# A change to a kernel

A Trainium2 kernel in raw Bass. Each change is traced through the code before it is run; then its result is given, and at the end why.

## The inputs

From the reference program:

~~~python
D_MODEL = 1024
BATCH = 1
SEQ = 512
DEPTH = 1
DEC_BATCH = 8
DEC_SEQ = 4
PAST_LEN = 256
PAGE_SIZE = 128
HEAD_DIM = 64
N_HEADS = 12
ATTN_WIDTH = N_HEADS * HEAD_DIM
CONV_CH = D_MODEL - ATTN_WIDTH
CONV_GROUPS = CONV_CH // HEAD_DIM
CONV_WIDTH = 31
IN_COLS = 3 * ATTN_WIDTH + 2 * CONV_CH
DILATIONS = ((128, 1), (512, 4), (2048, 16))
MAX_WINDOW = 2048
BAND_BLOCK = 128
ROPE_THETA = 10000.0
ATTN_SCALE = HEAD_DIM ** -0.5
NEG_INF = -1e30
N_KEYS = 128
N_EXPERTS = N_KEYS * N_KEYS
PEER_HEADS = 8
PEER_TOPK = 16
D_QUERY = 256
HALF_Q = D_QUERY // 2
PEER_CHUNK = 256
RMS_EPS = 1e-6
LN_EPS = 1e-5
kernel_name = 'hymba_conformer_dilated_peer_step'
_drawn_inputs = setup_inputs
def setup_inputs(seed: int = 0) -> dict:
    key = jax.random.key(seed)
    ks = jax.random.split(key, 20)
    w_buf = min(MAX_WINDOW, PAST_LEN)
    def nrm(k, shape, s):
        return s * jax.random.normal(k, shape, jnp.float32)
    return {
        'x_prompt': nrm(ks[0], (BATCH, SEQ, D_MODEL), 1.0),
        'x_sample': nrm(ks[1], (DEC_BATCH, DEC_SEQ, D_MODEL), 1.0),
        'cache_k': nrm(ks[2], (DEPTH, DEC_BATCH, w_buf, N_HEADS, HEAD_DIM), 1.0),
        'cache_v': nrm(ks[3], (DEPTH, DEC_BATCH, w_buf, N_HEADS, HEAD_DIM), 1.0),
        'state_conv': nrm(ks[4], (DEPTH, DEC_BATCH, CONV_WIDTH - 1, CONV_CH), 0.5),
        'norm1_g': 1.0 + nrm(ks[5], (DEPTH, D_MODEL), 0.01),
        'w_in': nrm(ks[6], (DEPTH, D_MODEL, IN_COLS), D_MODEL ** -0.5),
        'conv_w': nrm(ks[7], (DEPTH, CONV_WIDTH, CONV_CH), CONV_WIDTH ** -0.5),
        'conv_b': nrm(ks[8], (DEPTH, CONV_CH), 0.01),
        'conv_ln_g': 1.0 + nrm(ks[9], (DEPTH, CONV_CH), 0.01),
        'conv_ln_b': nrm(ks[10], (DEPTH, CONV_CH), 0.01),
        'w_out': nrm(ks[11], (DEPTH, D_MODEL, D_MODEL), D_MODEL ** -0.5),
        'norm2_g': 1.0 + nrm(ks[12], (DEPTH, D_MODEL), 0.01),
        'w_query': nrm(ks[13], (DEPTH, D_MODEL, PEER_HEADS * D_QUERY), D_MODEL ** -0.5),
        'sub_keys1': nrm(ks[14], (DEPTH, N_KEYS, HALF_Q), HALF_Q ** -0.5),
        'sub_keys2': nrm(ks[15], (DEPTH, N_KEYS, HALF_Q), HALF_Q ** -0.5),
        'expert_u': nrm(ks[16], (DEPTH, N_EXPERTS, D_MODEL), D_MODEL ** -0.5),
        'expert_v': nrm(ks[17], (DEPTH, N_EXPERTS, D_MODEL), 0.5),
        'final_g': 1.0 + nrm(ks[18], (D_MODEL,), 0.01),
    }
def setup_inputs(seed=0):
    import zlib
    import numpy as np
    out = dict(_drawn_inputs(seed))
    spreads = {}
    factors = {'norm1_g': 3.192,
     'conv_ln_g': 71.48,
     'conv_ln_b': 69.843,
     'final_g': 190.852,
     'conv_b': 4.051,
     'norm2_g': 22.762}
    for name, (base, spread) in spreads.items():
        noise = np.random.default_rng([zlib.crc32(name.encode()), seed]).standard_normal(out[name].shape)
        drawn = base * np.exp(spread * noise) if base else spread * noise
        out[name] = __import__('jax').numpy.asarray(drawn.astype(out[name].dtype))
    for name, factor in factors.items():
        out[name] = (out[name] * factor).astype(out[name].dtype)
    return out
~~~

## The kernel

This version passes the check below. Parts that the changes do not touch are left out, as marked.

~~~python
from contextlib import ExitStack
import numpy as np
import concourse.bass as bass
from concourse import mybir
F32 = mybir.dt.float32
F32R = mybir.dt.float32r
BF16 = mybir.dt.bfloat16
U32 = mybir.dt.uint32
ALU = mybir.AluOpType
ACT = mybir.ActivationFunctionType
AX_X = mybir.AxisListType.X
P = 128
D = 1024
KT = D // P
SEQ = 512
DEC_B, DEC_T = 8, 4
NS = DEC_B * DEC_T
T = SEQ + NS
HT = T // 2
TILES = 5
ROWS = [P] * 4 + [NS]
HD, NH = 64, 12
# ... lines 23 to 26 left out
PAST = 256
# ... lines 28 to 30 left out
GROUP = 4
HALF = PAIRS // 2
HALF_W = HALF * P
# ... lines 34 to 38 left out
PH, TOPK, NK = 8, 16, 128
SLOTS = PH * TOPK
# ... lines 41 to 43 left out
CG = 4
PARTS, GROUPS = 8, 4
NG = PARTS * GROUPS
DT = T - P
GT = 4
GB = 32
NB = DT // GB
TB = 8
BATCHES = DT // TB
SPLIT_AT = BATCHES - 5
HOTS = 3
KEPT = 2
# ... lines 56 to 59 left out
EARLY = RING = 32
LEAD = EARLY // (CG * GROUPS)
IN_HEADS = {0: 1, 1: 2, 2: 2, 3: 2, 4: 2, 5: 2, 6: 2, 7: 9}
EARLY_BUFS = 4
IN_GATES = EARLY - sum(IN_HEADS.values())
# ... lines 65 to 102 left out
def rope_tables():
# ... lines 104 to 107 left out
    pos[4, :NS] = PAST + np.tile(np.arange(DEC_T, dtype=np.float32), DEC_B)
# ... lines 109 to 138 left out
class Region:
# ... lines 140 to 147 left out
    def pair(self, name, name_r, shape):
        low = self.nc.alloc_sbuf_tensor_at(name_r, shape, F32R, offset=self.at)
# ... lines 150 to 154 left out
DUOS = ((9, 10), (0, 3), (1, 4), (2, 5), (6, 7), (8,))
# ... lines 156 to 171 left out
def project(nc, d, s):
    with ExitStack() as ctx:
# ... lines 174 to 201 left out
        turn_ps = [ctx.enter_context(nc.psum_tensor(f"turn{b}", [P, 512], F32)) for b in range(3)]
# ... lines 203 to 220 left out
        ident, qT, kT, v, gp, gs, catT = s.ident, s.qT, s.kT, s.v, s.gp, s.gs, s.catT
        y, cw, cb = s.y, s.cw, s.cb
        def of_duo(x, b, *more):
            first = place_of(DUOS[b][0])
            return x[(slice(None), slice(first, first + len(DUOS[b])), *more)]
        @block.sync
        def _(sp):
# ... lines 228 to 239 left out
            sp.dma_start(ident[:], d.ident).then_inc(ident_in, 16)
            for i in range(4):
                sp.dma_start(xtok[i][:], d.x[i * P:(i + 1) * P]).then_inc(xtok_in[i], 16)
            for z in range(4):
                sp.dma_start(xtok[4][32 * z:32 * z + NS], d.x[SEQ:T]).then_inc(xtok_in[4], 16)
# ... lines 245 to 252 left out
            def store(b, i):
# ... lines 254 to 259 left out
                if b == 0 and i >= 3:
# ... lines 261 to 263 left out
                    else:
                        sp.dma_start(d.out_cs[:, TAPS - 1 - DEC_T:], g[0:NS, 0]).then_inc(g_stored, 16)
# ... lines 266 to 354 left out
        def _(dve):
# ... lines 356 to 410 left out
            def gate(i):
# ... lines 412 to 416 left out
            def take(b, i):
                f, r = TURNED.index((b, i)), ROWS[i]
                dve.wait_ge(turned, f + 1)
                src = turn_ps[f % 3][:, 0:4 * r].rearrange("p (j t) -> p j t", t=r)
# ... lines 421 to 460 left out
        def _(pe):
            def turn(b, i):
# ... lines 463 to 466 left out
                if b:
                    e = ROTATED.index((b, i))
                    pe.wait_ge(roped, e + 1)
                    src = qkr[0:r, e % 3]
                else:
                    pe.wait_ge(g_ready, i + 1)
                    src = g[0:r, i % 2]
# ... lines 474 to 513 left out
def mix(nc, d, s):
    first = [(i, h) for h in range(NH) for i in (3, 0)]
# ... lines 516 to 531 left out
    RING, DEEP = 2, 4
# ... lines 533 to 538 left out
    with ExitStack() as ctx:
# ... lines 540 to 562 left out
        o_ps = [ctx.enter_context(nc.psum_tensor(f"o_ps{b}", [P, 512], F32)) for b in range(2)]
        c_ps = ctx.enter_context(nc.psum_tensor("c_ps", [P, 512], F32))
# ... lines 565 to 578 left out
        ident, qT, kT, v, gp, gs, catT = s.ident, s.qT, s.kT, s.v, s.gp, s.gs, s.catT
# ... lines 580 to 599 left out
        def _(pool):
# ... lines 601 to 603 left out
            for j in range(PAIRS):
                for hh in range(2):
                    a, r0 = 64 * hh, 8 * (j % HALF) + 4 * hh
                    src = (catT if hh else qT)[a:a + 64, j, SEQ:T]
                    nc.gpsimd.tensor_copy(qbd[a:a + 64, :, j, :, r0:r0 + DEC_T],
                                          src.rearrange("p (b g t) -> p b g t", g=GROUP, t=DEC_T)).then_inc(qbd_ready, 1)
# ... lines 610 to 702 left out
        def _(act):
# ... lines 704 to 708 left out
            def copy(u):
# ... lines 710 to 715 left out
                else:
                    nc.scalar.copy(prT[:, u % DEEP, 0:PAST], t_ps[u % 2][:, 0:PAST])
                    nc.scalar.copy(prT[0:NS, u % DEEP, PAST:PAST + P], t_ps[u % 2][0:NS, PAST:PAST + P]).then_inc(copied, 1)
# ... lines 719 to 732 left out
        def _(dve):
# ... lines 734 to 750 left out
            def norm(u):
# ... lines 752 to 754 left out
                if not sample(u):
                    if h == 0 and i in (1, 2):
                        dve.wait_ge(c_turned, turn_number("heads", {2: 3, 1: 0}[i], 1) + 1)
                    out, src = attn[:, int(i < 2), h * HD:(h + 1) * HD], o_ps[u % 2][:, h % 2 * HD:(h % 2 + 1) * HD]
                else:
                    if h >= 2:
                        dve.wait_ge(c_turned, turn_number("sample", h - 2) + 1)
                    out, src = attn_s[:, h % 2], o_ps[u % 2][:, 0:HALF_W]
                nc.vector.tensor_scalar(out, src, rden[:, u:u + 1], None, ALU.mult).then_inc(normed, 1)
# ... lines 764 to 784 left out
            def take_sample(b):
                for hh in range(2):
                    a, j = 64 * hh, HALF * (b % 2)
                    src = c_ps[a:a + 64, 0:HALF * (P + 8)].rearrange("p (j x) -> p j x", x=P + 8)
                    src = src[:, :, 4 * hh:4 * hh + P].rearrange("p j (g y) -> p j g y", g=GROUP)[:, :, :, 0:DEC_T]
# ... lines 790 to 802 left out
            def norm_y(step, i):
# ... lines 804 to 809 left out
                if step == 1:
                    dve.wait_ge(stats, i + 2)
                    nc.vector.bn_aggr(mv[0:r, i], st[0:r, i]).then_inc(aggr, 1)
                    if i == TILES - 1:
                        dve.wait_ge(aggr, TILES)
                        nc.vector.tensor_scalar(lr[:, 0:4], mv[:, 0:4, 1], LN_EPS, None, ALU.add)
                        nc.vector.tensor_scalar(lr[0:NS, 4:5], mv[0:NS, 4, 1:2], LN_EPS, None, ALU.add
# ... lines 817 to 829 left out
            def gate_y(i):
                r = ROWS[i]
                dve.wait_ge(sig_ready, i + 1)
                nc.vector.tensor_tensor(yn[0:r, i], yn[0:r, i], ysig[0:r, i], ALU.mult).then_inc(gated, 1)
            for t in range(U + 9):
# ... lines 835 to 842 left out
                for n, (at, what, args) in enumerate(turns):
# ... lines 844 to 854 left out
def route(nc, d, s):
    with ExitStack() as ctx:
        base = Region(nc, -(-nc.sbuf_base // 32) * 32, GEL_AT)
        e1T, e2T, wT = (base(n, [P, T]) for n in ("e1T", "e2T", "wT"))
        h0 = base("h0", [P, D])
        row_f, w0 = base("row_f", [P, SLOTS]), base("w0", [P, SLOTS])
        iota_f = base("iota_f", [P, NK])
        h_high = base("h_high", [P, KT, DT], F32R)
        at = base.at
        h2T = base("h2T", [P, KT, T])
        h_low = nc.alloc_sbuf_tensor_at("h_low", [P, KT, T], F32R, offset=at)
        gel = nc.alloc_sbuf_tensor_at("gel", [P, RING, DT], F32, offset=GEL_AT)
# ... lines 867 to 872 left out
        u, u_low = u_region.pair("u", "u_low", [P, 2, KT, P])
        u_high = u_region("u_high", [P, 2, KT, P], F32R)
# ... lines 875 to 882 left out
        keysT = sb("keysT", [P, 2, NK])
        qh = sb("qh", [P, 4, T])
        sc = sb("sc", [P, 2, TILES, 2, NK])
# ... lines 886 to 897 left out
        tops = sb("tops", [P, TILES, PH, TOPK])
        ef = sb("ef", [P, 2, TILES, PH, TOPK])
        gsum = sb("gsum", [P, TILES, PH])
        shift = sb("shift", [P, TILES, PH, TOPK])
        banks = [ctx.enter_context(nc.psum_tensor(f"bank{b}", [P, 512], F32)) for b in range(8)]
        sb = Region(nc, u_region.at, GEL_AT)
        gate = sb("gate", [P, 2, NB, CG, GB])
        staged = nc.alloc_sbuf_tensor_at("staged", [P, 2, NK, GB], F32, offset=sb.at)
        v_at = sb.at
        vv, v_low = sb.pair("vv", "v_low", [P, 2, CG, VC])
        v_high = sb("v_high", [P, 2, CG, VC], F32R)
        rows = sb("rows", [P, ROW_BUFS, D])
        assert v_at + 2 * NK * GB * 4 <= sb.at
        making = Region(nc, sb.at, GEL_AT)
        count = making("count", [P, NK, 2], BF16)
        e1b, e2b = (making(n, [P, DT], BF16) for n in ("e1b", "e2b"))
        hot = making("hot", [P, HOTS, TB, NK])
        placed = making("placed", [P, HOTS, TB, NK])
        hot_b = making("hot_b", [P, 2, TB // 2, NK, 2], BF16)
        here = making("here", [P, TB // 2, NK, 2], BF16)
        p_high = sb("p_high", [P, 2 * CG, DT], F32R)
        p_low = sb("p_low", [P, 2 * CG, DT], F32R)
# ... lines 920 to 924 left out
        assert (TILES + 1) * D <= RING // 2 * DT
        back = nc.alloc_sbuf_tensor_at("x1_back", [P, TILES, D], F32, offset=GEL_AT)
        gf = nc.alloc_sbuf_tensor_at("gf", [P, D], F32, offset=GEL_AT + TILES * D * 4)
        end_banks = (None, banks[6:8], banks[4:6], banks[0:2], banks[2:4])
        kept_ps, y_ps, a_ps, g_ps = banks[4:4 + KEPT], banks[0:4], banks[6:8], banks[0:4]
        SUMMED = KT - KEPT
        assert SUMMED * GROUPS % 4 == 0
# ... lines 932 to 938 stand in the diff
        rooted, inverted, scaled = sem("rooted"), sem("inverted"), sem("scaled")
        x_turned, h_taken, h0_ready = sem("x_turned"), sem("h_taken"), sem("h0_ready")
        x1_stored = sem("x1_stored")
        q_done, q_taken, s_done, s_taken = sem("q_done"), sem("q_taken"), sem("s_done"), sem("s_taken")
        half_step, cand_ready, top_step = sem("half_step"), sem("cand_ready"), sem("top_step")
        split_ready, hit_ready, picked, decoded = sem("split_ready"), sem("hit_ready"), sem("picked"), sem("decoded")
        shifted, gate_exp, gate_step, gates = sem("shifted"), sem("gate_exp"), sem("gate_step"), sem("gates")
        first_half_done, tops_kept, place_step = sem("first_half_done"), sem("tops_kept"), sem("place_step")
        rows_set = sem("rows_set")
        slot_turned, slot_taken = sem("slot_turned"), sem("slot_taken")
# ... lines 949 to 951 left out
        a_done, acted, gated = sem("a_done"), sem("acted"), sem("gated")
        v_done, y_added = sem("v_done"), sem("y_added")
        hot_ready, g_done, g_taken = sem("hot_ready"), sem("g_done"), sem("g_taken")
        gates_stored = [sem(f"gates_stored{b}") for b in range(2)]
        gate_in = [sem(f"gate_in{b}") for b in range(2)]
        h_rounded, h_split = sem("h_rounded"), sem("h_split")
# ... lines 958 to 961 left out
        keys_made = sem("keys_made")
# ... lines 963 to 972 left out
        ident, catT, yT = s.ident, s.catT, s.yT
        HALVES = 10
        TOPS = 5
        def early_after(n):
            first = sum(IN_HEADS.get(m, 0) for m in range(n))
            return range(first, first + IN_HEADS.get(n, 0))
        def early_with(b):
            return [EARLY - IN_GATES + b] if b < IN_GATES else []
# ... lines 981 to 992 left out
                for gg in range(GROUPS):
                    group(part, gg, 0, 1)
        def steps(part, gg, fetch):
            known = isinstance(part, int)
            share = [fetch // GROUPS] * GROUPS
            if known and part == 0:
# ... lines 999 to 1016 stand in the diff
            return v_in[m % 2], 16 * (VS // 2 * WIDE + g - WIDE + 1)
        def first_row(part):
            return 0 if isinstance(part, int) and part == 0 else FPP * part - (FPP - FETCH[0])
        def ahead(part, gg, c):
            return CG * (GROUPS * part + gg) + c + EARLY
        def slot(part, gg, c):
            at = CG * gg + c
            if isinstance(part, int):
                return gel[:, (CG * GROUPS * part + at) % RING]
            return gel[:, bass.ds(part % 2 * (CG * GROUPS) + at, 1)].rearrange("p o t -> p (o t)")
# ... lines 1027 to 1031 left out
        def _(sp):
            sp.dma_start(x1[:, 0:4], d.x[0:SEQ].rearrange("(i p) n -> p i n", p=P)).then_inc(x_in, 16)
            sp.dma_start(x1[0:NS, 4], d.x[SEQ:T]).then_inc(x_in, 16)
# ... lines 1035 to 1043 left out
            def load_early(q):
                wait(sp, a_done, q - EARLY_BUFS + 1)
                sp.dma_start(early[:, q % EARLY_BUFS], d.uT[q]).then_inc(early_in[q % EARLY_BUFS], 16)
            def load_u(q, par):
                first = isinstance(q, int) and q < EARLY + 2
                sp.wait_ge(a_done, q - EARLY_BUFS + 1 if first else q - 1)
                sp.dma_start(u[:, par], d.uT[bass.ds(q, 1)].rearrange("o p k e -> (o p) k e")).then_inc(u_in[par], 16)
# ... lines 1051 to 1054 left out
            sp.dma_start(d.x1[SEQ:T], x1[0:NS, 4]).then_inc(x1_stored, 16)
# ... lines 1056 to 1059 left out
                load_early(q)
            for n in range(PH):
                if n + 2 < PH:
                    load_query(n + 2)
                for q in early_after(n):
                    load_early(q + EARLY_BUFS)
            for b in range(NB):
# ... lines 1067 to 1087 stand in the diff
                sp.dma_start(piece(part, gg, m)[0], d.v[:, bass.ds(g, 1), :, m * VC:(m + 1) * VC
                                                        ].rearrange("p o c n -> p (o c) n")
                             ).then_inc(piece_in(part, gg, m)[0], 16)
            def load_gates(part, gg):
                g = GROUPS * part + gg
# ... lines 1093 to 1100 stand in the diff
                        load_u(ahead(part, gg, *at), at[0] % 2)
                    if what == "m" and at[0] == 1 and (fetch or (part, gg) != (PARTS - 1, GROUPS - 1)):
                        load_gates(*((part, gg + 1) if gg < GROUPS - 1 else (part + 1, 0)))
                    if what == "w":
                        load_v(*of_group(part, gg, *at))
            run_parts(sp, group)
            for m in range(2, VS):
                load_v(PARTS - 1, GROUPS - 1, m)
            sp.wait_ge(p_split, CG * GROUPS * (PARTS - 1))
            sp.wait_ge(x1_stored, 32)
            sp.dma_start(back[:, 0:4], d.x1[0:SEQ].rearrange("(i p) n -> p i n", p=P)).then_inc(back_in, 16)
            sp.dma_start(back[0:NS, 4], d.x1[SEQ:T]).then_inc(back_in, 16)
            sp.dma_start(gf[:], spread(d.gf, [P, D])).then_inc(back_in, 16)
            for i in range(TILES):
                sp.wait_ge(done, i + 1)
                sp.dma_start(d.out_y[i * P:i * P + ROWS[i]], back[0:ROWS[i], i]).then_inc(stored, 16)
            sp.wait_ge(stored, 16 * TILES)
        @block.tensor
        def _(pe):
            def out_projection(i):
                if i == 4:
                    wait(pe, added, 2 * i - 3)
                    for k in range(KT):
                        for g in range(4):
                            ins = pe.matmul(banks[0][32 * g:32 * g + NS, 0:D // 4], catT[:, k, cols(i)],
# ... lines 1126 to 1128 left out
                for n in range(2):
                    b = 2 * (i % 2) + n
                    wait(pe, added, 2 * i + n - 3)
                    for k in range(KT):
                        ins = pe.matmul(banks[b][0:ROWS[i]], catT[:, k, cols(i)], wo[:, k, n * 512:(n + 1) * 512],
                                        start=(k == 0), stop=(k == KT - 1))
                    ins.then_inc(outed, 1)
            def turn(i):
                r = ROWS[i]
                pe.wait_ge(scaled, i + 1)
                for n in range(2):
                    b = 4 + 2 * (i % 2) + n
                    wait(pe, h_taken, 2 * i + n - 3)
                    for j in range(4):
                        k = 4 * n + j
                        ins = pe.transpose(banks[b][:, j * r:(j + 1) * r], xr[0:r, i % 2, k * P:(k + 1) * P],
                                           ident[0:r, 0:r])
# ... lines 1146 to 1154 left out
            def head(n):
                it, hh = n // 2, n % 2
                for half in range(2):
                    b = 2 * hh + half
                    pe.wait_ge(wq_in[b], 16 * (it + 1))
                    for z in range(2):
                        q = 4 * it + b
                        wait(pe, q_taken, 2 * q + z - 3)
                        for k in range(KT):
                            ins = pe.matmul(banks[2 * half + z][:, 0:HT], wq[:, b, k], h2T[:, k, z * HT:(z + 1) * HT],
# ... lines 1165 to 1170 left out
                for i in range(TILES):
                    u_ = TILES * n + i
                    wait(pe, s_taken, u_ - SBANKS + 1)
                    for half in range(2):
                        ins = pe.matmul(banks[4 + u_ % SBANKS][0:ROWS[i], half * NK:(half + 1) * NK],
                                        qh[:, 2 * hh + half, cols(i)], keysT[:, half], start=True, stop=True)
                    ins.then_inc(s_done, 1)
            def activate_early(q, halves=(0, 1)):
                if 0 in halves:
                    pe.wait_ge(early_in[q % EARLY_BUFS], 16 * (q // EARLY_BUFS + 1))
                    wait(pe, acted, q - 1)
                for k in range(KT // 2 * halves[0], KT // 2 * (halves[-1] + 1)):
                    ins = pe.matmul(a_ps[q % 2][:, 0:DT], early[:, q % EARLY_BUFS, k], h2T[:, k, P:T],
                                    start=(k == 0), stop=(k == KT - 1))
                if 1 in halves:
                    ins.then_inc(a_done, 1)
            def activate(q, par):
                pe.wait_ge(u_split, q - EARLY + 1)
                wait(pe, acted, q - 1)
                if isinstance(q, int) and q == EARLY:
                    pe.wait_ge(h_split, KT)
                for k in range(KT):
                    high, low = h_high[:, k], h_low[:, k, P:T]
                    for n, (x, y) in enumerate(((u_high, high), (u_high, low), (u_low, high))):
# ... lines 1195 to 1215 stand in the diff
                pe.wait_ge(hot_made, n + 1)
                if t % GT == 0:
                    wait(pe, g_taken, bank - GBANKS + 1)
                pe.matmul(g_ps[bank % GBANKS][:, t % GT * NK:(t % GT + 1) * NK], hot[:, n % HOTS, at],
                          placed[:, n % HOTS, at], start=True, stop=True).then_inc(g_done, 1)
                if t % (GB // 2) == GB // 2 - 1:
                    for q in early_with(t // GB):
                        activate_early(q, (t // (GB // 2) % 2,))
            pe.wait_ge(g_taken, DT // GT)
            def weigh(part, gg, m):
# ... lines 1226 to 1229 left out
                if m == 0:
                    pe.wait_ge(p_split, CG * (g + 1))
                if m >= KEPT:
                    wait(pe, y_added, SUMMED * g + m - KEPT - 3)
                known = isinstance(part, int)
                opens = m >= KEPT or known and part == gg == 0
                closes = m >= KEPT or known and (part, gg) == (PARTS - 1, GROUPS - 1)
                out = (y_bank(gg, m) if m >= KEPT else kept_ps[m])[:, 0:DT]
                _, top, rest = piece(part, gg, of)
                for c in range(CG):
                    high = p_high[:, CG * (gg % 2) + c]
                    low = p_low[:, CG * (gg % 2) + c]
                    for n, (x, y) in enumerate(((top, high), (top, low), (rest, high))):
                        ins = pe.matmul(out, x[:, c, at:at + P], y, start=(opens and c == 0 and n == 0),
                                        stop=(closes and c == CG - 1 and n == 2))
                ins.then_inc(v_done, 1)
            def group(part, gg, fetch, phase):
                for what, *at in steps(part, gg, fetch):
# ... lines 1248 to 1252 left out
            def turn_back(i, m):
                if m < KEPT or i == 2:
                    pe.wait_ge(kept_taken, KEPT)
                if m >= KEPT:
                    pe.wait_ge(y_added, SUMMED * (NG - 1) + m - KEPT + 1)
                r = ROWS[i]
                ins = pe.transpose(end_banks[i][m // 4][0:r, m % 4 * P:(m % 4 + 1) * P], yT[:, m, cols(i)], ident[:])
                if m % 4 == 3:
                    ins.then_inc(y_turned, 1)
            for m in range(KT):
                weigh(PARTS - 1, GROUPS - 1, m)
# ... lines 1264 to 1274 left out
        def _(act):
            for i in range(TILES):
                r = ROWS[i]
# ... lines 1278 to 1281 left out
                if i == 4:
                    act.wait_ge(outed, 2 * TILES)
                    for g in range(4):
                        ins = nc.scalar.copy(xr[0:NS, 0, g * D // 4:(g + 1) * D // 4],
                                             banks[0][32 * g:32 * g + NS, 0:D // 4])
# ... lines 1287 to 1294 left out
            def head(n):
                it, hh = n // 2, n % 2
                for half in range(2):
                    b = 2 * hh + half
                    for z in range(2):
# ... lines 1300 to 1302 left out
                        nc.scalar.copy(qh[:, b, z * HT:(z + 1) * HT], banks[2 * half + z][:, 0:HT]).then_inc(q_taken, 1)
                for i in range(TILES):
                    r = ROWS[i]
# ... lines 1306 to 1309 left out
                    nc.scalar.copy(sc[0:r, hh, i].rearrange("p a n -> p (a n)"),
                                   banks[4 + u_ % SBANKS][0:r, 0:2 * NK]).then_inc(s_taken, 1)
            def gelu(q):
                act.wait_ge(a_done, q + 1)
                nc.scalar.activation(gel[:, q], a_ps[q % 2][:, 0:DT], ACT.Gelu_apprx_tanh).then_inc(acted, 1)
            act.wait_ge(h_taken, 2 * TILES)
            for n in range(PH):
# ... lines 1317 to 1320 left out
            nc.scalar.activation(tops[:, 0:4], tops[:, 0:4], ACT.Exp)
            nc.scalar.activation(tops[0:NS, 4], tops[0:NS, 4], ACT.Exp).then_inc(gate_exp, 1)
            for q in early_after(PH - 1)[6:]:
                gelu(q)
            for k in range(KT):
                nc.scalar.copy(h_high[:, k], h2T[:, k, P:T]).then_inc(h_rounded, 1)
# ... lines 1327 to 1331 left out
            def round_u(q, par):
                act.wait_ge(u_in[par], 8 * (q - EARLY - par) + 16)
                nc.scalar.copy(u_high[:, par], u[:, par]).then_inc(u_rounded, 1)
            whole(0)
            for b in range(NB):
                for at in range(0, GB, GT):
# ... lines 1338 to 1341 left out
                    if at == 0 and b >= 2:
                        act.wait_ge(gates_stored[b % 2], 16 * (b // 2))
# ... lines 1344 to 1350 left out
            def later_gelu(part, gg, c):
                q = ahead(part, gg, c)
                act.wait_ge(p_split, q - RING + 1)
                act.wait_ge(a_done, q + 1)
                nc.scalar.activation(slot(part, gg, c), a_ps[c % 2][:, 0:DT], ACT.Gelu_apprx_tanh).then_inc(acted, 1)
            def round_v(part, gg, m):
                loaded, value = piece_in(part, gg, m)
                act.wait_ge(loaded, value)
                x, high, _ = piece(part, gg, m)
                nc.scalar.copy(high, x).then_inc(v_rounded, 1)
            def round_p(part, gg, c):
                g = GROUPS * part + gg
                act.wait_ge(gated, CG * g + c + 1)
                wait(act, v_done, KT * (g - 1))
                nc.scalar.copy(p_high[:, CG * (gg % 2) + c], slot(part, gg, c)).then_inc(p_rounded, 1)
            def group(part, gg, fetch, phase):
                for what, *at in steps(part, gg, fetch):
# ... lines 1368 to 1375 left out
                    if what == "c" and not phase:
                        act.wait_ge(row_used, first_row(part) + fetch)
# ... lines 1378 to 1405 left out
        def _(pool):
# ... lines 1407 to 1431 left out
            nc.gpsimd.memset(yT[:, KEPT:KT, P:T], 0.0).then_inc(y_zero, 1)
# ... lines 1433 to 1438 left out
            pool.wait_ge(g_done, DT)
            nc.gpsimd.memset(dots[:], 0.0).then_inc(y_zero, 1)
            nc.gpsimd.memset(y0[:], 0.0).then_inc(y_zero, 1)
            for b in range(2):
                pool.wait_ge(gates_stored[b], 16 * ((NB + 1 - b) // 2))
                pool.wait_ge(gates_copied[b], 16 * ((NB + 1 - b) // 2))
# ... lines 1445 to 1462 left out
        def _(dve):
# ... lines 1464 to 1500 left out
            def search(it, hh, i):
                r = ROWS[i]
                u = TILES * (2 * it + hh) + i
                dve.wait_ge(s_taken, u + 1)
# ... lines 1505 to 1524 left out
            def search_sums(it, hh, i):
                r = ROWS[i]
# ... lines 1527 to 1539 left out
            def split(it, hh):
# ... lines 1541 to 1543 left out
                if not (isinstance(it, int) and it == 0):
# ... lines 1545 to 1563 left out
                dst = tops[:, :, bass.ds(n, 1)].rearrange("p i o k -> p i (o k)")
                nc.vector.tensor_copy(dst, top[:, hh]).then_inc(tops_kept, 1)
            def hits(it, hh):
                n = 2 * it + hh
                for half in range(2):
                    dve.wait_ge(split_ready, 2 * (n + 1))
                    wait(dve, decoded, 2 * (2 * n + half - 1))
                    for lo, hi, r in ((0, 4, P), (4, 5, NS)):
# ... lines 1572 to 1576 left out
            def decode(it, hh):
                n = 2 * it + hh
                for half in range(2):
                    for g, (lo, hi, r) in enumerate(((0, 4, P), (4, 5, NS))):
                        dve.wait_ge(picked, 4 * n + 2 * half + g + 1)
                        dst = ef[0:r, half, lo:hi, bass.ds(n, 1)].rearrange("p i o k -> p i (o k)")
                        nc.vector.tensor_reduce(dst, hit[0:r, half, lo:hi].rearrange("p i k j -> p i j k"), AX_X,
                                                ALU.add).then_inc(decoded, 1)
            def head(it, hh):
                first = isinstance(it, int) and it == 0
# ... lines 1587 to 1594 left out
                elif not first:
# ... lines 1596 to 1600 left out
            for it in range(1, PH // 2):
                for hh in range(2):
                    head(it, hh)
            decode(PH // 2 - 1, 1)
            dve.wait_ge(tops_kept, PH)
            parts = ((0, 4, P), (4, 5, NS))
            for lo, hi, r in parts:
                for i in range(lo, hi):
                    ins = nc.vector.tensor_tensor(shift[0:r, i], tops[0:r, i], spread(tops[0:r, i, :, 0:1], [r, PH, TOPK]),
                                                  ALU.subtract)
                ins.then_inc(gate_step, 1)
            for n, (lo, hi, r) in enumerate(parts):
                dve.wait_ge(gate_step, n + 1)
                nc.vector.tensor_copy(tops[0:r, lo:hi], shift[0:r, lo:hi]).then_inc(shifted, 1)
            dve.wait_ge(decoded, 4 * PH)
            flat = lambda x: x.rearrange("p h k -> p (h k)")
            nc.vector.scalar_tensor_tensor(out=row_f[:], in0=flat(ef[:, 0, 0]), scalar=float(NK),
                                           in1=flat(ef[:, 1, 0]), op0=ALU.mult, op1=ALU.add)
            dve.wait_ge(iota_f_in, 16)
            dve.wait_ge(half_step, HALVES * TILES * PH)
            nc.vector.tensor_copy(count[:], spread(iota_f[:].rearrange("p (k o) -> p k o", o=1), [P, NK, 2])
                                  ).then_inc(keys_made, 1)
# ... lines 1623 to 1634 stand in the diff
            for n, (lo, hi, r) in enumerate(parts):
                dve.wait_ge(gate_step, 2 + n + 1)
                nc.vector.reciprocal(gsum[0:r, lo:hi], gsum[0:r, lo:hi]).then_inc(gate_step, 1)
            for n, (lo, hi, r) in enumerate(parts):
                dve.wait_ge(gate_step, 4 + n + 1)
                for i in range(lo, hi):
                    inv = gsum[0:r, i].rearrange("p (h o) -> p h o", o=1)
                    ins = nc.vector.tensor_tensor(tops[0:r, i], tops[0:r, i], spread(inv, [r, PH, TOPK]), ALU.mult)
# ... lines 1643 to 1648 stand in the diff
            dve.wait_ge(keys_made, 3)
            def for_batch(x, n):
                x = x[:, n * TB:(n + 1) * TB].rearrange("p (g o t) -> p g o t", o=1, t=2)
                return spread(x, [P, TB // 2, NK, 2])
            counts = spread(count[:].rearrange("p (o k) t -> p o k t", o=1), [P, TB // 2, NK, 2])
# ... lines 1654 to 1668 stand in the diff
                                        ).then_inc(hot_ready, 1)
                wait(dve, placed_made, n)
                nc.vector.tensor_tensor(here[:], counts, for_batch(e2b, n), ALU.is_equal).then_inc(here_made, 1)
                wait(dve, g_done, TB * (n - HOTS + 1))
                dve.wait_ge(here_made, n + 1)
                w = wT[:, P + n * TB:P + (n + 1) * TB].rearrange("p (g t o) -> p g t o", t=2, o=1)
                nc.vector.tensor_tensor(placed[:, n % HOTS].rearrange("p (g t) k -> p g t k", t=2),
                                        here[:].rearrange("p g k t -> p g t k"),
                                        spread(w, [P, TB // 2, 2, NK]), ALU.mult).then_inc(placed_made, 1)
            def split_v(part, gg, m):
                x, high, rest = piece(part, gg, m)
                low(rest, x, high, v_rounded, VS * (GROUPS * part + gg) + m + 1).then_inc(v_split, 1)
            def split_p(part, gg, c):
                g = GROUPS * part + gg
                wait(dve, v_done, KT * (g - 1))
                low(p_low[:, CG * (gg % 2) + c], slot(part, gg, c), p_high[:, CG * (gg % 2) + c], p_rounded,
                    CG * g + c + 1).then_inc(p_split, 1)
            def multiply(part, gg, c):
                q = CG * (GROUPS * part + gg) + c
                if c == 0 and isinstance(part, int) and part == 0 and gg < 2:
                    for b in range(2):
                        dve.wait_ge(gates_copied[b], 16 * ((NB + 1 - b) // 2))
                elif c == 0:
                    dve.wait_ge(gate_in[gg % 2], 16 * (GROUPS // 2 * part + gg // 2))
                dve.wait_ge(acted, q + 1)
                x = slot(part, gg, c).rearrange("p (b t) -> p b t", t=GB)
                nc.vector.tensor_tensor(x, x, gate[:, gg % 2, :, c], ALU.mult).then_inc(gated, 1)
            def add(part, gg, m):
# ... lines 1697 to 1701 left out
                acc = yT[:, m, P:T]
                nc.vector.tensor_tensor(acc, acc, y_bank(gg, m)[:, 0:DT], ALU.add).then_inc(y_added, 1)
            def take_kept(m):
                dve.wait_ge(v_done, KT * (NG - 1) + m + 1)
                nc.vector.tensor_copy(yT[:, m, P:T], kept_ps[m][:, 0:DT]).then_inc(kept_taken, 1)
            def own(part, fetch, phase):
                first = first_row(part) - SLOTS * phase
                return slice(first, first + fetch) if isinstance(part, int) else bass.ds(first, fetch)
            def number(part, fetch, phase):
                wait(dve, row_used, first_row(part))
                slots = own(part, fetch, phase)
                ins = nc.vector.tensor_scalar(row_u[:, 0:fetch], row_f[:, slots], 1.0, None, ALU.mult)
                if phase:
                    dve.wait_ge(coef_ready, len(FETCH))
                    ins = nc.vector.tensor_scalar(coef_p[:, 0:fetch], coef[:, slots], 1.0, None, ALU.mult)
# ... lines 1717 to 1734 left out
            def coefficients(part, fetch):
                dve.wait_ge(dots_gelu, part + 1)
                slots = own(part, fetch, 0)
                nc.vector.tensor_tensor(coef[:, slots], dots[:, 0:fetch], w0[:, slots], ALU.mult
                                        ).then_inc(coef_ready, 1)
            def group(part, gg, fetch, phase):
                for what, *at in steps(part, gg, fetch):
                    if what == "m":
                        multiply(part, gg, *at)
                    elif what == "v":
                        add(*before(part, gg), *at)
                    elif what == "i":
                        number(part, fetch, phase)
                    elif what == "d":
                        use_row(part, *at, phase)
                    elif what == "c" and not phase:
                        coefficients(part, fetch)
                    elif what == "u":
                        split_u(ahead(part, gg, *at), at[0] % 2)
                    elif what == "p":
                        split_p(part, gg, *at)
                    elif what == "w":
                        split_v(*of_group(part, gg, *at))
            run_parts(dve, group)
            for m in range(2, VS):
                split_v(PARTS - 1, GROUPS - 1, m)
            def add_back(i, n):
# ... lines 1762 to 1768 left out
                r = ROWS[i]
# ... lines 1770 to 1772 left out
            def scale(i):
                r = ROWS[i]
# ... lines 1775 to 1777 left out
            def gain(i):
                r = ROWS[i]
# ... lines 1780 to 1786 left out
            for m in range(KEPT, KT):
                add(PARTS - 1, GROUPS - 1, m)
# ... lines 1789 to 1811 left out
def build(nc, d):
    with ExitStack() as ctx:
        def kept(stack, name, shape, dt=F32):
            return stack.enter_context(nc.sbuf_tensor(name, shape, dt))
# ... lines 1816 to 1895 left out
~~~

## The check

Each version is built for the chip and then run in the instruction-level simulator with its race detector on. The run must end, and the outputs must be finite and agree with the reference within bounds. A version can fail by a data race, a semaphore race, a deadlock, NaN or inf, wrong values, a read of memory that it has not written, or a refusal by the build. The simulator fills memory that was never written with NaN and refuses most reads of bytes that still belong to an earlier tile.

## Change 1, to the kernel above

~~~diff
--- before.py
+++ after.py
@@ -932,7 +932,7 @@
         def y_bank(gg, m):
             return y_ps[(SUMMED * gg + m - KEPT) % 4]
         GBANKS, SBANKS = 4, 2
-        gates_kept = nc.dram_tensor("gates_kept", (NB, P, NK, GB), F32, kind="Internal").ap()
+        gates_kept = nc.dram_tensor("gates_kept", (NG, P, NB, CG * GB), F32, kind="Internal").ap()
         x_in, g2_in, keys_in, iota_in = sem("x1_in"), sem("g2_in"), sem("keys_in"), sem("iota_in")
         wq_in = [sem(f"wq_in{b}") for b in range(4)]
         outed, joined, added, squared, meaned = (sem(x) for x in ("outed", "joined", "added", "squared", "meaned"))
@@ -999,18 +999,18 @@
                 share = [FIRST_ROWS] + [(fetch - FIRST_ROWS) // (GROUPS - 1)] * (GROUPS - 1)
             return group_steps(gg, not (known and part == gg == 0), fetch > 0, sum(share[:gg]), share[gg],
                                known and part == PARTS - LEAD - 1 and gg == GROUPS - 1,
-                               not fetch, not fetch and GROUPS * part + gg > WIDE)
-        WIDE = GROUPS * (PARTS - LEAD)
-        def wide(part):
-            return isinstance(part, int) and part >= PARTS - LEAD
+                               not fetch, not fetch and GROUPS * part + gg > WIDE + 1)
+        WIDE = GROUPS * (PARTS - LEAD) - 1
+        def wide(part, gg):
+            return isinstance(part, int) and GROUPS * part + gg >= WIDE
         def piece(part, gg, m):
-            if wide(part) and m >= 2:
+            if wide(part, gg) and m >= 2:
                 view = lambda x: x[:, m % 2].rearrange("p k e -> p (k e)").rearrange("p (c n) -> p c n", c=CG)
                 return view(u), view(u_high), view(u_low)
             return vv[:, m % 2], v_high[:, m % 2], v_low[:, m % 2]
         def piece_in(part, gg, m):
             g = GROUPS * part + gg
-            if not wide(part):
+            if not wide(part, gg):
                 return v_in[m % 2], 16 * (VS // 2 * g + m // 2 + 1)
             if m >= 2:
                 return u_in[m % 2], 8 * (NK - EARLY) + 16 * (g - WIDE + 1)
@@ -1067,21 +1067,23 @@
                 sp.wait_ge(g_taken, GB // GT * (b + 1))
                 sp.dma_start(gate[:, :, b], staged[:, b % 2, 0:2 * CG].rearrange("p (g c) t -> p g c t", c=CG)
                              ).then_inc(gates_copied[b % 2], 16)
-                sp.dma_start(gates_kept[b], staged[:, b % 2]).then_inc(gates_stored[b % 2], 16)
+                sp.dma_start(gates_kept[:, :, b].rearrange("g p n -> p g n"),
+                             staged[:, b % 2].rearrange("p (g c) t -> p g (c t)", c=CG)).then_inc(gates_stored[b % 2], 16)
                 for q in early_with(b):
                     if q + EARLY_BUFS < EARLY:
                         load_early(q + EARLY_BUFS)
                     elif q + EARLY_BUFS < EARLY + 2:
                         load_u(q + EARLY_BUFS, q % 2)
-            for b in range(2):
-                sp.wait_ge(gates_stored[b], 16 * ((NB + 1 - b) // 2))
             def load_v(part, gg, m):
                 g = GROUPS * part + gg
-                if wide(part) and m >= 2:
+                if isinstance(part, int) and g == m == 0:
+                    for b in range(2):
+                        sp.wait_ge(gates_stored[b], 16 * ((NB + 1 - b) // 2))
+                if wide(part, gg) and m >= 2:
                     sp.wait_ge(a_done, NK)
                     if g > WIDE:
                         sp.wait_ge(v_done, KT // VS * (VS * (g - 1) + m + 1))
-                elif wide(part) and g > WIDE:
+                elif wide(part, gg) and g > WIDE:
                     sp.wait_ge(v_done, KT // VS * (VS * (g - 1) + m + 1))
                 else:
                     wait(sp, v_done, KT // VS * (VS * g + m - 1))
@@ -1093,8 +1095,8 @@
                 if isinstance(part, int) and g < 2:
                     return
                 wait(sp, gated, CG * (g - 1))
-                src = gates_kept[:, :, bass.ds(CG * g, CG), :].rearrange("b k c t -> k b (c t)")
-                sp.dma_start(gate[:, gg % 2].rearrange("k b c t -> k b (c t)"), src).then_inc(gate_in[gg % 2], 16)
+                src = gates_kept[bass.ds(g, 1)].rearrange("o k b n -> (o k) (b n)")
+                sp.dma_start(gate[:, gg % 2].rearrange("k b c t -> k (b c t)"), src).then_inc(gate_in[gg % 2], 16)
             def group(part, gg, fetch, phase):
                 for what, *at in steps(part, gg, fetch):
                     if what == "u" and not (isinstance(part, int) and part == gg == 0 and at[0] < 2):
@@ -1195,21 +1197,24 @@
                         ins = pe.matmul(a_ps[par][:, 0:DT], x[:, par, k], y,
                                         start=(k == 0 and n == 0), stop=(k == KT - 1 and n == 2))
                 ins.then_inc(a_done, 1)
+            def turn_slots():
+                pe.wait_ge(decoded, 4 * PH)
+                pe.wait_ge(s_taken, TILES * PH)
+                for n in range(3):
+                    if n == 2:
+                        pe.wait_ge(gates, 2)
+                    for i in range(TILES):
+                        r = ROWS[i]
+                        src = ef[0:r, n, i] if n < 2 else tops[0:r, i]
+                        dst = banks[n][:, i * P:(i + 1) * P] if i < 4 else banks[3 + n // 2][:, n * NS:(n + 1) * NS]
+                        ins = pe.transpose(dst, src.rearrange("p h k -> p (h k)"), ident[0:r, 0:r])
+                    ins.then_inc(slot_turned, 1)
             for n in range(PH):
                 head(n)
                 for q in early_after(n):
+                    if q == EARLY - IN_GATES - 1:
+                        turn_slots()
                     activate_early(q)
-            pe.wait_ge(decoded, 4 * PH)
-            pe.wait_ge(s_taken, TILES * PH)
-            for n in range(3):
-                if n == 2:
-                    pe.wait_ge(gates, 2)
-                for i in range(TILES):
-                    r = ROWS[i]
-                    src = ef[0:r, n, i] if n < 2 else tops[0:r, i]
-                    dst = banks[n][:, i * P:(i + 1) * P] if i < 4 else banks[3 + n // 2][:, n * NS:(n + 1) * NS]
-                    ins = pe.transpose(dst, src.rearrange("p h k -> p (h k)"), ident[0:r, 0:r])
-                ins.then_inc(slot_turned, 1)
             for t in range(DT):
                 bank, (n, at) = t // GT, divmod(t, TB)
                 pe.wait_ge(placed_made, n + 1)
@@ -1623,12 +1628,6 @@
             def take_slots(n, dst):
                 nc.vector.tensor_copy(dst[:, 0:SEQ], banks[n][:])
                 nc.vector.tensor_copy(dst[:, SEQ:T], banks[3 + n // 2][:, n * NS:(n + 1) * NS]).then_inc(slot_taken, 1)
-            dve.wait_ge(slot_turned, 2)
-            take_slots(0, e1T)
-            take_slots(1, e2T)
-            dve.wait_ge(slot_taken, 2)
-            nc.vector.tensor_copy(e1b[:], e1T[:, P:T]).then_inc(keys_made, 1)
-            nc.vector.tensor_copy(e2b[:], e2T[:, P:T]).then_inc(keys_made, 1)
             dve.wait_ge(gate_exp, 1)
             for lo, hi, r in parts:
                 nc.vector.tensor_reduce(gsum[0:r, lo:hi], tops[0:r, lo:hi], AX_X, ALU.add).then_inc(gate_step, 1)
@@ -1643,6 +1642,12 @@
                 ins.then_inc(gates, 1)
             dve.wait_ge(gates, 1)
             nc.vector.tensor_copy(w0[:], flat(tops[:, 0]))
+            dve.wait_ge(slot_turned, 2)
+            take_slots(0, e1T)
+            take_slots(1, e2T)
+            dve.wait_ge(slot_taken, 2)
+            nc.vector.tensor_copy(e1b[:], e1T[:, P:T]).then_inc(keys_made, 1)
+            nc.vector.tensor_copy(e2b[:], e2T[:, P:T]).then_inc(keys_made, 1)
             dve.wait_ge(slot_turned, 3)
             take_slots(2, wT)
             dve.wait_ge(slot_taken, 3)
@@ -1654,15 +1659,16 @@
             def low(part, whole, high, rounded, value):
                 dve.wait_ge(rounded, value)
                 return nc.vector.tensor_tensor(part, whole, high.bitcast(F32), ALU.subtract)
-            def split_h():
-                for k in range(KT):
-                    low(h_low[:, k, P:T], h2T[:, k, P:T], h_high[:, k], h_rounded, k + 1).then_inc(h_split, 1)
+            def split_h(k):
+                low(h_low[:, k, P:T], h2T[:, k, P:T], h_high[:, k], h_rounded, k + 1).then_inc(h_split, 1)
             def split_u(q, par):
                 low(u_low[:, par], u[:, par], u_high[:, par], u_rounded, q - EARLY + 1).then_inc(u_split, 1)
             for n in range(BATCHES):
+                if n == SPLIT_AT - KT:
+                    dve.wait_ge(a_done, EARLY)
+                if SPLIT_AT - KT <= n < SPLIT_AT:
+                    split_h(n - SPLIT_AT + KT)
                 if n == SPLIT_AT:
-                    dve.wait_ge(a_done, EARLY)
-                    split_h()
                     split_u(EARLY, 0)
                 wait(dve, hot_made, n - 1)
                 nc.vector.tensor_tensor(hot_b[:, n % 2], counts, for_batch(e1b, n), ALU.is_equal
~~~

### Trace

1. Hunks in order.
   - `gates_kept` goes from (NB,P,NK,GB) to (NG,P,NB,CG*GB), in DRAM.
   - `WIDE` drops by one, and `wide`, `piece`, `piece_in` and the last flag of `steps` follow. This touches `u`, `u_high`, `u_low`, `vv`, `u_in` and `v_in`.
   - SP: the store is re-laid, and the `gates_stored` waits move into `load_v` at g == m == 0. `load_v` takes `wide(part, gg)`, and the source in `load_gates` changes.
   - PE: the slot transposes become `turn_slots()`, called before `activate_early(q)` at q == EARLY - IN_GATES - 1. Banks 0-4; waits `decoded`, `s_taken`, `gates`.
   - DVE: `take_slots(0/1)` and the `e1b`/`e2b` copies move behind the gate arithmetic.
   - DVE: `split_h` becomes per-k, over batches SPLIT_AT-KT to SPLIT_AT-1, and the `a_done` wait moves to the first of them.

2. Constants: T = 512+32 = 544, DT = 416, NB = 13, BATCHES = 52, SPLIT_AT = 47, KT = 8. `IN_HEADS` sums to 1+6*2+9 = 22, so IN_GATES = 10. LEAD = 32/16 = 2. NG = 32.

3. `gates_kept` layout. The store for b has destination `gates_kept[:, :, b]` as [p, 32, 128] and source `staged[:, b % 2]` as [p, 32, (c t)=128]. Shapes agree, in runs of 512 bytes. That is 4096 runs, or 256 per engine at k = 16, far below 65,535. The load for g reads [128, 13*128], contiguous per partition, into `gate[:, gg % 2]` flattened as (b c t). Element (b, c, t) of group g is expert 4g+c on both sides, so the layouts match.

4. Moved `gates_stored` waits. Who reads the DRAM bytes, or overwrites `staged`, before them? `load_gates` returns for g < 2, so its first real load is g = 2, issued in group 1. `vv` lies over `staged`, and its first writer is load_v(0,0,0), which now holds the waits: 16*7 for b=0 and 16*6 for b=1, matching seven and six stores. `group_steps` and `of_group` are left out, so it cannot be read that load_v(0,0,0) precedes every other `load_v`. The trailing `load_v(PARTS - 1, GROUPS - 1, m)` for m = 2, 3 suggests pieces 0,1 in the group itself and 2,3 in the next. The wait for `gates_copied` is absent on SP in both versions; the change adds nothing there.

5. Wide pieces, with WIDE = 4*6-1 = 23.
   - Last flag: g > 24, numerically what it was.
   - `u_in[par]`: 48 loads of experts give 768 = 8*96. Piece (23,2) then expects 768+16 and (24,2) 768+32, correct.
   - `v_in`: groups 0-22 give 46 loads per parity. (23,0) expects 16*47, (24,0) 16*48, correct.
   - Reuse: (24,0) overwrites (23,0) and waits `v_done` >= 2*(4*23+1) = 186, which is the end of that piece. (23,0) takes the else branch, 2*(92-1) = 182, the end of (22,2). (23,2) goes into `u` after `a_done` >= 128, when all expert products have read `u_high` and `u_low`.
   - Could that wait block SP before the loads of u blocks 124-127? Those come in groups 22 and 23, and piece (23,2) seems to be loaded in group 24. The order sits in left-out lines, so this stays unproved but plausible.

6. `turn_slots` before activate_early(21). `early_after(7)` is 13..21. activate_early(20) waits `acted` >= 19, so GELUs 0..18. ACT's printed loop after the exponentials runs `early_after(PH - 1)[6:]` = 19, 20, 21, so GELUs to 18 evidently come first (those lines are left out). PE then waits `gates` >= 2. DVE reaches that from `gate_exp`, which ACT posts without needing a_done 20 or more. So no ring forms here. Banks 0-3 held query products; `s_taken` >= 40 follows the last query copies on ACT, because the scores are computed from `qh`. Banks 6 and 7 of `a_ps` are untouched.

7. DVE reordering. `slot_turned` 2 still stands before `take_slots(0/1)`, `slot_taken` 2 before `e1b`/`e2b`, and `keys_made` 3 before the batches. `count` takes its increment earlier, so the total is still 3. PE writes `g_ps` (banks 0-3) only after `placed_made` >= 1, which DVE posts after its `slot_taken` waits. This closes.

8. Per-k `split_h`. `h_low` sits at the same offset as `h2T`, so the subtraction is in place and every early activation must be done first. Hence `dve.wait_ge(a_done, EARLY)`, that is 32, now at n = 47-8 = 39. Can `a_done` be 32 by then?
   - PE spreads the last ten early activations over the batch loop. `early_with(b)` is [22+b] for b < 10, so q = 31 belongs to b = 9, t = 288..319.
   - `if t % (GB // 2) == GB // 2 - 1` fires at t = 303, giving half 18 % 2 = 0, and at t = 319, giving half 19 % 2 = 1. Only `if 1 in halves` increments `a_done`. The 32nd increment therefore comes after t = 319.
   - t = 319 gives `divmod(319, 8)` = (39, 7). From t = 312 on, PE waits `placed_made` >= 40 and `hot_made` >= 40.
   - The 40th `placed_made` comes from the `placed` multiply at the end of DVE iteration n = 39, whose `hot_ready` comes from there too.
   - DVE stands at the top of iteration 39, before both.

9. Trips around it. At n = 38, DVE makes batch 38 and posts `placed_made` = 39. PE runs t = 304..311 and stops at t = 312. `a_done` is 31: q = 30 ended at t = 287, and q = 31 has only its first half. DVE needs 32. In the old code the wait stood at n = 47, when batches 39..46 were already made, so t = 319 could run. Could another increment supply the 32nd? `activate(q)` for q >= 32 follows this loop in PE's program and also needs `u_split`, which DVE posts later. Nothing else printed raises `a_done`.

10. Weighing. The layout, the counts of the wide pieces and the slot move close or stay plausible. The ring in steps 8 and 9 rests entirely on printed lines and holds on every schedule: DVE waits for `a_done` 32, PE waits for `placed_made` 40, and each is posted only behind the other's wait. It is met before any wide piece is used. The forecast is a deadlock in the gate-making loop at batch 39.

Verdict before the run: it deadlocks (chance of passing: 3 in 100).

### Result

The version deadlocked.

~~~text
DeadlockException: Deadlock detected!
simulate(): machine quiescent with 7 timeline(s) still parked — deadlock:
  Core 0: DVE waits for PE, PE waits for DVE.
  The program has branches, so an instruction said to be still to come may never run.
  Core 0: DVE is stuck at I-16510 (EventSemaphore, just before kernel.py:1661): a_done (Sem147) is 31 and must be >= 32. PE I-6515 (Matmult, kernel.py:1185) would add 1, but comes 19 instructions after I-6488, where PE is stuck; 64 more instructions would add to it.
  Core 0: PE is stuck at I-6488 (EventSemaphore, just before kernel.py:1224): placed_made (Sem199) is 39 and must be >= 40. DVE I-16518 (TensorTensor, kernel.py:1681) would add 1, but comes 5 instructions after I-16510, where DVE is stuck; 12 more instructions would add to it.
  Core 0: ACT is stuck at I-12034 (EventSemaphore, just before kernel.py:1335): hot_ready (Sem180) is 39 and must be >= 40. DVE I-16513 (TensorTensor, kernel.py:1674) would add 1, but comes 2 instructions after I-16510, where DVE is stuck; 12 more instructions would add to it.
  Core 0: PL is stuck at I-13583 (Memset, kernel.py:1445): g_done (Sem181) is 312 and must be >= 416. PE I-6489 (Matmult, kernel.py:1224) would add 1, but comes 1 instruction after I-6488, where PE is stuck; 103 more instructions would add to it.
  Core 0: SP is stuck at I-3596 (DMACopy, kernel.py:1068): g_taken (Sem182) is 76 and must be >= 80. ACT I-12037 (TensorCopy, kernel.py:1350) would add 1, but comes 2 instructions after I-12034, where ACT is stuck; 27 more instructions would add to it.
~~~

## Trying a fix

Steps 8 and 9 found it: DVE parks at `a_done` 31 of 32 and PE at `placed_made` 39 of 40. The repair must put the wait behind batch 39's posts yet keep one split per batch, so the eight splits move to batches 40 to 47.

~~~diff
--- before.py
+++ after.py
@@ -1665,8 +1665,8 @@
                 low(u_low[:, par], u[:, par], u_high[:, par], u_rounded, q - EARLY + 1).then_inc(u_split, 1)
             for n in range(BATCHES):
-                if n == SPLIT_AT - KT:
+                if n == SPLIT_AT - KT + 1:
                     dve.wait_ge(a_done, EARLY)
-                if SPLIT_AT - KT <= n < SPLIT_AT:
-                    split_h(n - SPLIT_AT + KT)
+                if SPLIT_AT - KT < n <= SPLIT_AT:
+                    split_h(n - SPLIT_AT + KT - 1)
                 if n == SPLIT_AT:
                     split_u(EARLY, 0)
~~~

Before the wait at batch 40, DVE has posted `placed_made` 40 and `hot_ready` 40. PE then needs `g_taken` 76, already reached, and `hot_made` 40, likely posted by ACT in left-out lines, to finish t = 319. The splits take k = 0 to 7 and the eighth still precedes `split_u(EARLY, 0)`. The remaining risk is the untested part behind the old deadlock: the moved store waits and the loading order of wide pieces. A pass is likely. Chance of passing: 84 in 100.

The patched version passed the check.

The run confirms that the wait closes at batch 40 and that the re-laid stores, the moved waits and the wide pieces hold in the simulator; the patched version was not run on a chip. It cures the fault and keeps the spread splits. It gives up one batch of lead: the eighth split now shares batch 47 with `split_u(EARLY, 0)`. The forecast guessed at left-out lines for who posts `hot_made`; no printed line shows a second place to mend.

## Why change 1 failed

The rule: of two in-order streams that wait on each other, neither wait may stand ahead of its own stream's post that the other stream needs to reach the awaited increment. It comes from the code and the message. Before the change the wait stood at n = 47, with batches 39 to 46 already made. It cannot be dropped, since `h_low` lies over `h2T`, which the early activations read. A chip would hang too (not run).

The trace in hindsight. The forecast was right, and steps 8 and 9 decided it; both recount correctly and match the message.

Steps 4, 5 and 6 rested partly on left-out lines: the order of the first `load_v`, the place of piece (23,2) and the earlier GELUs. The failing run settled part of this. PE was past `turn_slots()` and had finished 31 early activations, so step 6 formed no ring, and DVE had made 39 batches, so step 7's reordering did not block. SP had passed the re-laid stores of the first nine blocks, but the loads of `gates_kept` and the wide pieces lay behind the deadlock. The patched version leaves those lines as the change wrote them and passes, which bears them out in the simulator.

To carry over. When a wait is moved to an earlier trip of a loop, compute the trip of the other engine that posts the awaited increment, and check that everything this trip needs from the waiting engine, directly or through a third one, is posted ahead of the new place of the wait.
